# A change to a kernel

A Trainium2 kernel in Tile. Each change is traced through the code before it is run; then its result is given, and at the end why.

## The inputs

From the reference program:

~~~python
D_MODEL = 1024
BATCH = 1
SEQ = 512
DEPTH = 1
D_MIX = D_MODEL
D_ATTN = D_MIX // 2
D_LRU = D_MIX - D_ATTN
HEAD_DIM = 64
N_ATTN_HEADS = D_ATTN // HEAD_DIM
N_LRU_BLOCKS = 8
LRU_BLOCK = D_LRU // N_LRU_BLOCKS
CONV_WIDTH = 4
LRU_C = 8.0
Q_BLOCK = 128
N_GROUPS = 4
EXPERTS_PER_GROUP = 4
N_EXPERTS = N_GROUPS * EXPERTS_PER_GROUP
TOP_K_IN_GROUP = 2
D_EXPERT = D_MODEL // 2
LN_EPS = 1e-5
RMS_EPS = 1e-6
NEG_INF = -1e30
DEEPNORM_ALPHA = (2.0 * DEPTH) ** 0.25
DEEPNORM_BETA = (8.0 * DEPTH) ** -0.25
D_IN = 3 * D_ATTN + N_ATTN_HEADS + 2 * D_LRU
kernel_name = "fox_rglru_hmoe_adaln_deepnorm_block"
_first_inputs = setup_inputs
_narrow_inputs = setup_inputs
~~~

## The kernel

This version passes the check below. Parts that the changes do not touch are left out, as marked.

~~~python
from contextlib import ExitStack
import concourse.bass as bass
import concourse.tile as tile
from concourse import mybir
from concourse._compat import with_exitstack
from concourse.masks import make_identity
F32 = mybir.dt.float32
F32R = mybir.dt.float32r
BF = mybir.dt.bfloat16
I32 = mybir.dt.int32
AF = mybir.ActivationFunctionType
OP = mybir.AluOpType
AX = mybir.AxisListType
PSUM = bass.MemoryType.PSUM
DRAM = bass.MemoryType.DRAM
ET = mybir.EngineType
S = 512
D = 1024
NT = 4
NH = 8
NE = 16
DE = 512
NST = 2
CAPS = [128] * NST + [192, 160, 128, 112, 96, 96, 80, 80] + [64] * 6
XCAP = 64
SEQ = [0, 1, 10, 2, 4, 11, 3, 5, 12, 6, 7, 13, 8, 9, 14, 15]
NSLOT = 32
LOV = (1672,)
NPRE_ = 3
PG = (1,)
ALPHA = 2.0 ** 0.25
BIG = 8192
MAN = {ET.SP, ET.PE}
def TAIL(d):
    S, N, T, PV, oh, oe, L, SS, RT, RE, RL, UM, UMv, UA, UAv, SX = (d[k] for k in ("S_", "N_", "T_", "PV_", "oh", "oe", "L", "SS", "RT", "RE", "RL", "UM", "UMv", "UA", "UAv", "SX"))
    open_e3, ada11, ada2, ahead, pre_split, st = (d[k] for k in ("open_e3", "ada11", "ada2", "ahead", "pre_split", "st"))
    return [
        S[9], oh(3, 0), T[8], N[9], PV[7], oe(3, 0),
        S[10], oh(3, 1), T[9], N[10], PV[8], oe(3, 1), SS[2],
        oh(2, 0), L[3][0], T[10], PV[9], oe(2, 0), ada11,
        oh(2, 1), L[3][1], PV[10], SS[1], oe(2, 1), open_e3,
        oh(1, 0), L[3][2], L[2][0], SS[0], oe(1, 0), L[3][3], L[2][1], oh(1, 1), RT[3], oe(1, 1),
        RE[3], L[2][2], L[1][0], oh(0, 0), UM[3], RL[3], L[2][3], oe(0, 0), L[1][1], oh(0, 1), RT[2], RE[2],
        oe(0, 1), L[0][0], L[1][2], UA[3], L[0][1], RL[2], SX[3], UMv[2], L[0][2], L[1][3], UA[2], RT[1], RE[1],
        L[0][3], RT[0], RE[0], RL[1], UMv[1], UA[1], UM[0], SX[2], SX[1], ahead(3), ada2(11), UA[0],
        pre_split(0), pre_split(1), RL[0], SX[0],
    ]
@with_exitstack
def block_kernel(ctx, tc, x, c, w_ada, b_ada, w_in, b_f, conv_w, conv_b, w_rg, b_rg, w_ig, b_ig,
                 lru_lambda, g_attn, g_lru, w_out, ln1_g, ln1_b, w_grp, b_grp, w_exp, b_exp,
                 w_e_gate, w_e_up, w_e_down, ln2_g, ln2_b, out, dbg=None):
    nc = tc.nc
    V, A, G, T, SP = nc.vector, nc.scalar, nc.gpsimd, nc.tensor, nc.sync
    dbg = dbg or {}
    cnt = [0]
    def mark(n):
        if "_marks" in dbg:
            dbg["_marks"].append((nc.next_id(), n))
    def nm(p):
        cnt[0] += 1
        return f"{p}{cnt[0]}"
    cp = ctx.enter_context(tc.tile_pool(name="cp", bufs=1))
    tp = ctx.enter_context(tc.tile_pool(name="tp", bufs=10))
    sp_ = ctx.enter_context(tc.tile_pool(name="sp", bufs=4))
    pp = ctx.enter_context(tc.tile_pool(name="pp", bufs=8, space=PSUM))
    dp = ctx.enter_context(tc.tile_pool(name="dp", bufs=1, space=DRAM))
    ctx.enter_context(tc.manual_schedule(engines=MAN))
    def const(shape, dt, name):
        return cp.tile(shape, dt, name=name)
    def t2k(shape, dt=F32, name="t2k"):
        return tp.tile(shape, dt, tag="t2k", name=nm(name))
    def sm(shape, dt=F32, name="sm"):
        return sp_.tile(shape, dt, tag=name, name=nm(name))
    def ps(shape=(128, 512), dt=F32):
        return pp.tile(list(shape), dt, tag="ps", name=nm("ps"))
    def split(hi, lo, src):
        A.copy(hi, src)
        V.tensor_sub(lo, src, hi.bitcast(F32))
    def mm3(o, l, r, start, stop):
        T.matmul(o, l[0], r[0], start=start, stop=False)
        T.matmul(o, l[0], r[1], start=False, stop=False)
        T.matmul(o, l[1], r[0], start=False, stop=stop)
    def bcast_row(dram_row, n):
        return bass.AP(tensor=dram_row.tensor, offset=dram_row.offset, ap=[[0, 128], [1, n]])
    mark('constants')
    ident = const([128, 128], F32, "ident")
    make_identity(nc, ident)
    utri = t2k([128, 128], name="utri")
    G.memset(utri, 1.0)
    G.affine_select(utri, utri, pattern=[[1, 128]], compare_op=OP.is_gt, fill=0.0, base=0, channel_multiplier=-1)
    utrib = const([128, 128], BF, "utrib")
    V.tensor_copy(utrib, utri)
    onesb = const([128, 128], BF, "onesb")
    G.memset(onesb, 1.0)
    ones1 = const([128, 1], F32, "ones1")
    G.memset(ones1, 1.0)
    nhalf = const([128, 4], F32, "nhalf")
    G.memset(nhalf, -0.5)
    selp = const([128, 8], F32, "selp")
    V.tensor_add(selp, ident[:, 0:8], ident[:, 32:40])
    V.tensor_add(selp, selp, ident[:, 64:72])
    V.tensor_add(selp, selp, ident[:, 96:104])
    s4 = const([128, 1], F32, "s4")
    V.tensor_reduce(s4, ident[:, 0:97:32], axis=AX.X, op=OP.add)
    s5 = const([128, 128], F32, "s5")
    V.tensor_add(s5, s4.to_broadcast([128, 128]), ident[:, 1:2].to_broadcast([128, 128]))
    iota1 = t2k([128, 128], name="iota1")
    G.iota(iota1, pattern=[[1, 128]], base=1, channel_multiplier=0, allow_small_or_imprecise_dtypes=True)
    iota1b = const([128, 128], BF, "iota1b")
    V.tensor_copy(iota1b, iota1)
    cidx = const([128, NT, 2], BF, "cidx")
    G.iota(cidx[:, :, 0], pattern=[[0, NT]], base=0, channel_multiplier=1, allow_small_or_imprecise_dtypes=True)
    G.iota(cidx[:, :, 1], pattern=[[128, NT]], base=-BIG, channel_multiplier=0, allow_small_or_imprecise_dtypes=True)
    desc4 = const([128, 4], F32, "desc4")
    G.iota(desc4, pattern=[[-1, 4]], base=4, channel_multiplier=0, allow_small_or_imprecise_dtypes=True)
    desc16 = const([128, 16], F32, "desc16")
    G.iota(desc16, pattern=[[-1, 16]], base=16, channel_multiplier=0, allow_small_or_imprecise_dtypes=True)
    eio = const([128, 16], F32, "eio")
    G.iota(eio, pattern=[[1, 16]], base=0, channel_multiplier=0, allow_small_or_imprecise_dtypes=True)
    half = const([128, 1], F32, "half")
    V.tensor_single_scalar(half, ident[:, 0:1], 0.0, op=OP.mult)
    V.tensor_scalar(half[64:128], half[64:128], 1.0, None, op0=OP.add)
    keyb = const([128, 16], F32, "keyb")
    V.tensor_scalar(keyb, eio, -1.0, None, op0=OP.mult)
    for e in range(NST):
        V.tensor_scalar(keyb[:, e:e + 1], keyb[:, e:e + 1], 1e6 * (NST - e), None, op0=OP.add)
    NC_ = (S - min(CAPS)) // XCAP
    thr = const([128, 16, NC_], F32, "thr")
    p_ = 0
    while p_ < 16:
        n_ = 1
        while p_ + n_ < 16 and CAPS[p_ + n_] == CAPS[p_]:
            n_ += 1
        G.iota(thr[:, p_:p_ + n_, :], pattern=[[0, n_], [XCAP, NC_]], base=CAPS[p_], channel_multiplier=0,
               allow_small_or_imprecise_dtypes=True)
        p_ += n_
    mark('small parameters')
    c8 = t2k([8, 128], name="c8")
    SP.dma_start(c8, c.rearrange("o (k p) -> (o k) p", p=128))
    v64 = t2k([80, 128], name="v64")
    G.memset(v64[0:8], 0.0)
    A.dma_start(v64[8:24], b_ada[0, 0:2048].rearrange("(k p) -> k p", p=128))
    A.dma_start(v64[64:80], b_ada[0, 3072:5120].rearrange("(k p) -> k p", p=128))
    for r0, src in ((40, conv_b), (44, b_rg), (48, b_ig), (52, lru_lambda), (56, g_attn), (60, g_lru)):
        A.dma_start(v64[r0:r0 + 4], src.rearrange("o (k p) -> (o k) p", p=128))
# ... lines 146 to 151 left out
    ph = tc.alloc_tile_pool(name="ph", bufs=1, side="left")
    def m4(shape, dt, name="m4"):
        return ph.tile(shape, dt, tag="m4", bufs=6, name=nm(name))
    mh = [m4([128, 2, S], F32R, "mh") for _ in range(2)]
    ml = [m4([128, 2, S], F32R, "ml") for _ in range(2)]
    psel = tc.alloc_tile_pool(name="psel", bufs=1, side="left")
    identr = psel.tile([128, 128], F32R, name="identr")
# ... lines 159 to 162 left out
    mnegr = psel.tile([128, 128], F32R, name="mnegr")
    V.tensor_copy(mnegr, mneg)
    p0 = tc.alloc_tile_pool(name="p0", bufs=1, side="left")
    xt0 = [p0.tile([128, D], F32, name=f"x0{t}") for t in range(NT)]
    for t in range(NT):
        SP.dma_start(xt0[t], x[0, t * 128:(t + 1) * 128, :])
    rw = tc.alloc_tile_pool(name="rw", bufs=1, side="right")
    r1 = tc.alloc_tile_pool(name="r1", bufs=1, side="right")
    uh = r1.tile([128, 8, S], F32R, name="uh")
    ul = r1.tile([128, 8, S], F32R, name="ul")
    pz = tc.alloc_tile_pool(name="pz", bufs=1, side="right")
    NRW, NHL = 5, 4
    RAW = (rw, "raw", NRW)
    ring = [RAW] * NRW
    def raw(shape, name="raw", src=None):
        if src is None:
            src = ring[0]
            ring.append(ring.pop(0))
        pool, tag, n = src
        return pool.tile(shape, F32, tag=tag, bufs=n, name=nm(name))
    def hilo(shape):
        return (rw.tile(shape, F32R, tag="whi", bufs=NHL, name=nm("whi")),
                rw.tile(shape, F32R, tag="wlo", bufs=NHL, name=nm("wlo")))
# ... lines 186 to 198 left out
    hi_.__exit__(None, None, None)
    def ada_load(j, src=None):
        ws = []
        for kh in range(4):
            w = raw([128, 2, 512], "wa", src)
            SP.dma_start(w, w_ada[0, kh * 256:(kh + 1) * 256, j * 512:(j + 1) * 512].rearrange("(k p) n -> p k n", p=128))
            ws.append(w)
        return ws
    def ada_part(ws):
        mark("ada_part"+"-".join(str(z) for z in ()))
        p = ps()
        for k in range(8):
            kk = k % 4
            T.matmul(p[32 * kk:32 * kk + 32, :], cb[:, k, :], ws[k // 2][:, k % 2, :], start=k < 4, stop=k >= 4)
        part = t2k([128, 512], F32, "part")
        A.copy(part, p)
        return part
# ... lines 216 to 220 left out
    def ada_T(j, part):
        p = ps()
        for b in range(4):
            T.matmul(p[:, b:b + 1], part[:, b * 128:(b + 1) * 128], s4, start=True, stop=True)
        o, b0, dst, shift = (j % 2) * 4, *{0: (8, shT, True), 1: (16, sc1T, False), 3: (64, shfT, True), 4: (72, scfT, False)}[j // 2]
        if shift:
            V.tensor_add(dst[:, o:o + 4], p[:, 0:4], vt[:, b0 + o:b0 + o + 4])
        else:
            V.scalar_tensor_tensor(dst[:, o:o + 4], p[:, 0:4], 1.0, vt[:, b0 + o:b0 + o + 4], op0=OP.add, op1=OP.add)
    def rsqrt(dst, src, n=1):
        G.tensor_tensor(dst, src, nhalf[:, 0:n], op=OP.pow)
    def ln_stats(src):
        st = sm([128, 2, 6], name="st")
        for h in range(2):
            V.bn_stats(st[:, h, :], src[:, h * 512:(h + 1) * 512])
        mv = sm([128, 2], name="mv")
        V.bn_aggr(mv, st)
        ve = sm([128, 1], name="ve")
        V.tensor_scalar(ve, mv[:, 1:2], 1e-5, None, op0=OP.add)
        rs = sm([128, 1], name="rs")
        rsqrt(rs, ve)
        return mv[:, 0:1], rs
    mark('u = LN(x) * (1 + sc) +')
    xnT = p0.tile([128, 8, S], F32, name="xnT")
    def lnx(t):
        mark("lnx"+"-".join(str(z) for z in (t,)))
        mu, rs = ln_stats(xt0[t])
        V.tensor_scalar(xt0[t], xt0[t], mu, rs, op0=OP.subtract, op1=OP.mult)
        for g in range(2):
            p = ps([128, 4, 128])
            for b in range(4):
                T.transpose(p[:, b, :], xt0[t][:, (g * 4 + b) * 128:(g * 4 + b + 1) * 128], ident)
            (A.copy if g else V.tensor_copy)(xnT[:, g * 4:g * 4 + 4, t * 128:(t + 1) * 128], p)
    def win_load(c0):
        mark("win_load"+"-".join(str(z) for z in ()))
        r = raw([128, 8, 128], "wi")
        SP.dma_start(r, w_in[0, :, c0:c0 + 128].rearrange("(k p) n -> p k n", p=128))
        hl = hilo([128, 8, 128])
        A.copy(hl[0], r)
        (V if c0 in LOV else G if 1536 <= c0 else V).tensor_sub(hl[1], r, hl[0].bitcast(F32))
        return hl
# ... lines 262 to 266 left out
    def w_ahead():
        if len(whl) < len(wseq):
            whl.append(win_load(wseq[len(whl)]))
    pn = [0]
    def next_w():
        hl = whl[pn[0]]
        pn[0] += 1
        return hl
    u = (uh, ul)
    NPRE = NPRE_
    def u_half(g):
        for k in range(g * 4, g * 4 + 4):
            V.tensor_scalar(xnT[:, k, :], xnT[:, k, :], sc1T[:, k:k + 1], shT[:, k:k + 1], op0=OP.mult, op1=OP.add)
            A.copy(uh[:, k, :], xnT[:, k, :])
            (G if k in (5, 7) else V).tensor_sub(ul[:, k, :], xnT[:, k, :], uh[:, k, :].bitcast(F32))
    pre = []
    wf = p0.tile([128, 8, 32], F32, name="wf")
    A.dma_start(wf, w_in[0, :, 1536:1568].rearrange("(k p) n -> p k n", p=128))
    pfq = ps()
    def f_half(g):
        for k in range(4):
            T.matmul(pfq[32 * k:32 * k + 32, :], wf[:, g * 4 + k, :], xnT[:, g * 4 + k, :], start=g == 0, stop=g == 1)
    def proj_half(n, g):
        if g == 0:
            pre.append(ps())
        for k in range(g * 4, g * 4 + 4):
            mm3(pre[n], [w[:, k, :] for w in whl[n]], [w[:, k, :] for w in u], k == 0, k == 7)
    ws2 = ada_load(2, (pz, "pz", 4))
    ws0 = ada_load(0, RAW)
    w_ahead()
    ws3 = ada_load(3, (pz, "pz", 4))
    w_ahead()
    ws1 = ada_load(1, RAW)
    w_ahead()
    bdr = []
    for wsrc in (w_rg, w_ig):
# ... lines 303 to 307 left out
        bdr.append(r)
    part = ada_part(ws2)
    lnx(0)
    pst = ps()
# ... lines 312 to 316 left out
    lnx(3)
    part = ada_part(ws0)
    ada_T(0, part)
    u_half(0)
    f_half(0)
    proj_half(0, 0)
    ada_T(3, ada_part(ws3))
    ada_T(1, ada_part(ws1))
    u_half(1)
    for n in range(1, NPRE):
# ... lines 327 to 364 left out
    def proj():
        mark("proj"+"-".join(str(z) for z in ()))
        n = pn[0]
        hl = next_w()
        w_ahead()
        if n < NPRE:
            proj_half(n, 1)
            return pre[n]
        p = ps()
        for k in range(8):
            mm3(p, [w[:, k, :] for w in hl], [w[:, k, :] for w in u], k == 0, k == 7)
        return p
    rows = {}
    def ada_row1(j, src=None):
        part = ada_part(ada_load(j, src))
        G.dma_start(part[1:2, :], b_ada[0:1, j * 512:(j + 1) * 512])
        return part
    def ada_row2(j, part):
        mark("ada_row2"+"-".join(str(z) for z in (j,)))
        p = ps()
        T.matmul(p, s5, part, start=True, stop=True)
        o = slice((j % 2) * 512, (j % 2) * 512 + 512)
        if j < 6:
            V.tensor_scalar(gtm[:, o], p, 1.0, None, op0=OP.add)
        else:
            A.activation(gtf[:, o], p, AF.Identity, bias=1.0)
    gtm = psel.tile([128, D], F32, name="gtm")
    gtf = const([128, D], F32, "gtf")
    mark('fgate')
    sel = psel.tile([128, NH, 128], F32R, name="sel")
    V.tensor_copy(sel, selp.unsqueeze(2).to_broadcast([128, NH, 128]))
    ncum = psel.tile([128, S], F32R, name="ncum")
# ... lines 397 to 402 left out
    pl = tc.alloc_tile_pool(name="pl", bufs=1, side="left", reuse_waits="tile")
    bd = []
    def split_bd():
        for g, r in enumerate(bdr):
            hl = (pl.tile([128, 4, 128], F32R, name=f"bdh{g}"), pl.tile([128, 4, 128], F32R, name=f"bdl{g}"))
            split(hl[0], hl[1], r)
            bd.append(hl)
    la = pl.tile([128, 4, S], F32, name="la")
    lb = pl.tile([128, 4, S], F32, name="lb")
    lx = pl.tile([128, 4, S], F32, name="lx")
    def lru_conv(i, p):
        mark("lru_conv"+"-".join(str(z) for z in (i,)))
        xb = pl.tile([128, 3 + S], F32, tag="xb", bufs=2, name=nm("xb"))
# ... lines 416 to 432 left out
        A.activation(tr, pr, AF.Tanh, bias=hbr[:, i:i + 1], scale=0.5)
        ti = t2k([128, S], name="ti")
        A.activation(ti, pi, AF.Tanh, bias=hbr[:, 4 + i:5 + i], scale=0.5)
# ... lines 436 to 447 left out
        A.activation(fa, fa, AF.Ln, bias=1.0)
# ... lines 449 to 467 left out
    f_chain()
    parts = {}
    for i in range(2, 4):
        pg.append(proj())
        parts[2 + i] = ada_row1(2 + i)
    for i in range(4):
        A.activation(lb[:, i, :], lb[:, i, :], AF.Sqrt, scale=0.25)
# ... lines 475 to 485 left out
    def lru_ss():
        mark("lru_ss"+"-".join(str(z) for z in ()))
        for i in range(1, 4):
            G.tensor_add(lb[:, 0, :], lb[:, 0, :], lb[:, i, :])
        ssL = ps([128, 4])
        for t in range(NT):
            T.matmul(ssL[:, t:t + 1], lb[:, 0, t * 128:(t + 1) * 128], ones1, start=True, stop=True)
        V.tensor_scalar(rL, ssL, 1.0 / 512, 1e-6, op0=OP.mult, op1=OP.add)
        for t in range(NT):
            rsqrt(rL[:, t:t + 1], rL[:, t:t + 1])
# ... lines 496 to 498 left out
    def v_trans(g, vt_):
        mark("v_trans"+"-".join(str(z) for z in (g,)))
        p = ps([128, NT, 128])
        for t in range(NT):
            T.transpose(p[:, t, :], vt_[:, t * 128:(t + 1) * 128], ident)
        o = slice(g * 128, g * 128 + 128)
        split(vv[0][:, :, o], vv[1][:, :, o], p)
    for g in range(4):
        p = proj()
        if g == 1:
            lru_ss()
            pl.release()
            pa = tc.alloc_tile_pool(name="pa", bufs=1, side="left", reuse_waits="tile")
            vv = [pa.tile([128, NT, 512], F32R, name=f"v{j}") for j in range(2)]
# ... lines 513 to 517 left out
        if g < 2:
            ada_row2(4 + g, parts[4 + g])
        parts[6 + g] = ada_part(ada_load(6 + g))
        if g >= 2:
            ada_T(4 + g, parts[4 + g])
    qk = {}
    def qk_evac(i, n, p):
        mark("qk_evac"+"-".join(str(z) for z in (i,)))
        hl = [pa.tile([128, S], F32R, name=nm("qk")) for j in range(2)]
        if n == 0:
            A.mul(hl[0], p, 0.125)
            V.scalar_tensor_tensor(hl[1], p, 0.125, hl[0].bitcast(F32), op0=OP.mult, op1=OP.subtract)
        else:
            A.copy(hl[0], p)
            V.tensor_sub(hl[1], p, hl[0].bitcast(F32))
        qk[i, n] = hl
    qk_evac(0, 0, proj())
    v_trans(3, vT[3])
    ada_T(8, parts[8])
    qk_evac(0, 1, proj())
    ada_T(9, parts[9])
    scsh = dp.tile([2, D], F32, name="scsh")
    pst = ps()
    T.transpose(pst[0:16, 0:128], sfT, ident)
    sfr = t2k([16, 128], name="sfr")
    A.copy(sfr, pst[0:16, 0:128])
    G.dma_start(scsh.rearrange("a (k p) -> (a k) p", p=128), sfr)
    SP.dma_start(wr[:, :, 0:4], w_grp[0].rearrange("(k p) n -> p k n", p=128))
    SP.dma_start(wr[:, :, 4:20], w_exp[0].rearrange("(k p) n -> p k n", p=128))
    SP.dma_start(brow[:, 0:4], bcast_row(b_grp, 4))
    SP.dma_start(brow[:, 4:20], bcast_row(b_exp, 16))
    def fold_router():
        p = ps([128, 20])
        for k in range(8):
            T.matmul(p, shfT[:, k:k + 1].to_broadcast([128, 128]), wr[:, k, :], start=k == 0, stop=k == 7)
        V.tensor_add(brow, brow, p)
        V.tensor_mul(wr, wr, scfT.unsqueeze(2).to_broadcast([128, 8, 20]))
    st = {}
    def proj_chunks(i, n):
        def go(c):
            def f_():
                mark("proj_chunks"+"-".join(str(z) for z in (i,n,)))
                if c == 0:
                    st["hl"] = next_w()
                    w_ahead()
                    st["p"] = ps()
                hl, p = st["hl"], st["p"]
                for k in (2 * c, 2 * c + 1):
                    mm3(p, [w[:, k, :] for w in hl], [w[:, k, :] for w in u], k == 0, k == 7)
                if c == 3:
                    qk_evac(i, n, p)
            return f_
        return [go(c) for c in range(4)]
    def wo_raw(k):
        mark("wo_raw"+"-".join(str(z) for z in ()))
        r = raw([128, D], "wo", RAW)
        SP.dma_start(r, w_out[0, k * 128:(k + 1) * 128, :])
        (V if k % 2 else G).tensor_mul(r, r, gtm)
        return r
    def wo_fold(r, gcol):
        mark("wo_fold"+"-".join(str(z) for z in ()))
        hl = hilo([128, D])
        g = vt[:, gcol:gcol + 1]
        A.mul(hl[0], r, g)
        V.scalar_tensor_tensor(hl[1], r, g, hl[0].bitcast(F32), op0=OP.mult, op1=OP.subtract)
        return hl
    def load_wo(n, k0):
        def f_():
            st[n] = [wo_raw(k0 + k) for k in range(4)]
        return f_
    def fold_wo(n, gcol, ks):
        def f_():
            for k in ks:
                st[n][k] = wo_fold(st[n][k], gcol + k)
        return f_
    def open_e1():
        r1.release()
        st["e1"] = tc.alloc_tile_pool(name="e1", bufs=1, side="right", reuse_waits="tile")
        st["er"] = (st["e1"], "er", NE1)
        st["xt"] = [raw([128, D], "xt", st["er"]) for t in range(NT)]
        for t in range(NT):
            SP.dma_start(st["xt"][t], x[0, t * 128:(t + 1) * 128, :])
    def x_alpha(t):
        def f_():
            A.mul(X(t), X(t), ALPHA)
        return f_
    def X(t):
        return st["xt"][t]
    def lru_out(t, h):
        def f_():
            mark("lru_out"+"-".join(str(z) for z in (t,h,)))
            p = ps()
            for k in range(4):
                mm3(p, [m[k // 2][:, k % 2, t * 128:(t + 1) * 128] for m in (mh, ml)],
                    [w[:, h * 512:(h + 1) * 512] for w in st["woL"][k]], k == 0, k == 3)
            xs = X(t)[:, h * 512:(h + 1) * 512]
            return lambda: V.scalar_tensor_tensor(xs, p, rL[:, t:t + 1], xs, op0=OP.mult, op1=OP.add)
        return f_
    def ada1(j):
        def f_():
            parts[j] = ada_row1(j, st["er"])
        return f_
    def ada2(j):
        return lambda: ada_row2(j, parts[j])
    def load_rows():
        for n_, src in (("g1", ln1_g), ("b1", ln1_b), ("scf", scsh[1:2, :]), ("shf", scsh[0:1, :])):
            rowt[n_] = raw([128, D], n_, st["er"])
            SP.dma_start(rowt[n_], bcast_row(src, D))
    rowt = {}
    mark('expert weights')
    NE1, NE3, NE2 = 8, 8, 4
    wq = {}
    def e_src(e):
        for w in (w_e_gate, w_e_up):
            for g in range(4):
                if isinstance(e, int):
                    yield [128, 2, DE], w[0, e, g * 256:(g + 1) * 256, :].rearrange("(k p) n -> p k n", p=128)
                else:
                    yield [128, 2, DE], w[0, bass.ds(e, 1), g * 256:(g + 1) * 256, :].rearrange("o (k p) n -> p (o k) n", p=128)
        for g in range(4):
            if isinstance(e, int):
                yield [128, D], w_e_down[0, e, g * 128:(g + 1) * 128, :]
            else:
                yield [128, D], w_e_down[0, bass.ds(e, 1), g * 128:(g + 1) * 128, :].rearrange("o p n -> p (o n)")
    def e_split(r, eng=None):
        hl = hilo(list(r.shape))
        A.copy(hl[0], r)
        (eng or V).tensor_sub(hl[1], r, hl[0].bitcast(F32))
        return hl
    def e_load(e, n0=0, n1=12):
        mark("e_load"+"-".join(str(z) for z in ()))
        ws = []
        for shape, src in list(e_src(e))[n0:n1]:
            r = raw(shape, "er")
            SP.dma_start(r, src)
            ws.append(r)
        return ws
    mark('attention')
    u2d = dp.tile([S, D], F32, name="u2d")
    x2d = dp.tile([S, D], F32, name="x2d")
    lg = const([128, NT, 20], F32, "lg")
    rA = const([128, 4], F32, "rA")
    sqs, ats, prs, pts = {}, {}, {}, {}
    def n_pairs(qi):
        return (4, 2, 1, 1)[qi]
    def att_S(qi, i):
        mark("att_S"+"-".join(str(z) for z in (qi,i,)))
        ke, npr = (qi + 1) * 128, n_pairs(qi)
        qs = slice(qi * 128, ke)
        nmx = sm([128, 2, 4], name="nmx")
        ss = sm([128, 2, 4], name="ss")
        pr = [t2k([128, npr, ke], name="pr") for _ in range(2)]
        lg_ = [ps([128, npr, ke]) for _ in range(2)]
        for n in range(npr):
            for j in range(2):
                b = 64 * j
                o = lg_[j][:, n, :]
                ql = [q[b:b + 64, qs] for q in qk[i + n, 0]]
                kl = [k[b:b + 64, 0:ke] for k in qk[i + n, 1]]
                T.matmul(o, sel[b:b + 64, 2 * (i + n) + j, :], ncum[b:b + 64, 0:ke], start=True, stop=False)
                T.matmul(o, ql[0], kl[0], start=False, stop=False)
                T.matmul(o, ql[0], kl[1], start=False, stop=False)
                T.matmul(o, ql[1], kl[0], start=False, stop=False)
                T.matmul(lg_[j][:, n, qs], identr, mnegr, start=False, stop=True)
        for j in range(2):
            V.tensor_reduce(nmx[:, j, 0:npr], lg_[j], axis=AX.X, op=OP.max, negate=True)
        for n in range(npr):
            for j in range(2):
                A.activation(pr[j][:, n, :], lg_[j][:, n, :], AF.Exp, bias=nmx[:, j, n:n + 1], accum_out=ss[:, j, n:n + 1])
        prs[qi, i] = pr, ss
    def att_N(qi, i):
        mark("att_N"+"-".join(str(z) for z in (qi,i,)))
        pr, ss = prs[qi, i]
        rc = sm([128, 2, 4], name="rcs")
        npr = n_pairs(qi)
        V.reciprocal(rc[:, :, 0:npr], ss[:, :, 0:npr])
        for n in range(npr):
            for j in range(2):
                V.tensor_scalar(pr[j][:, n, :], pr[j][:, n, :], rc[:, j, n:n + 1], None, op0=OP.mult)
    def att_T(qi, i):
        mark("att_T"+"-".join(str(z) for z in (qi,i,)))
        pr = prs.pop((qi, i))[0]
        pts[qi, i] = []
        cols = [[(pr[j][:, q, :], kb) for j in range(2)] for q in range(n_pairs(qi)) for kb in range(qi + 1)]
        for k0 in range(0, len(cols), 2):
            cs = cols[k0:k0 + 2]
            p = ps([128, 2, 2, 128])
            for n, c in enumerate(cs):
                for j, (src, kb) in enumerate(c):
                    T.transpose(p[:, n, j, :], src[:, kb * 128:(kb + 1) * 128], ident)
            hl = [t2k([128, 2, 2, 128], F32R, "pt") for _ in range(2)]
            split(hl[0][:, 0:len(cs)], hl[1][:, 0:len(cs)], p[:, 0:len(cs)])
            pts[qi, i].append(hl)
    def att_PV(qi, i):
        mark("att_PV"+"-".join(str(z) for z in (qi,i,)))
        if i == 0:
            ats[qi] = m4([128, 2, 4, 128], F32R, "at")
            sqs[qi] = t2k([128, 4, 128], name="sq")
        npr = n_pairs(qi)
# ... lines 717 to 735 left out
    def att_ss(qi):
        mark("att_ss"+"-".join(str(z) for z in (qi,)))
        asq = ps([128, 1])
        for k in range(4):
            T.matmul(asq, sqs[qi][:, k, :], ones1, start=k == 0, stop=k == 3)
        V.tensor_scalar(rA[:, qi:qi + 1], asq, 1.0 / 512, 1e-6, op0=OP.mult, op1=OP.add)
        rsqrt(rA[:, qi:qi + 1], rA[:, qi:qi + 1])
# ... lines 743 to 750 left out
        A.activation(jk, src, AF.Square, bias=nmu, accum_out=vs)
# ... lines 752 to 756 left out
    def out_half(qi, h):
        def f_():
            mark("out_half"+"-".join(str(z) for z in (qi,h,)))
            p = ps()
            for k in range(4):
                mm3(p, (ats[qi][:, 0, k, :], ats[qi][:, 1, k, :]), [w[:, h * 512:(h + 1) * 512] for w in st["woA"][k]], k == 0, k == 3)
            xs = X(qi)[:, h * 512:(h + 1) * 512]
            osum[qi, h] = sm([128, 1], name=f"xsum{h}")
            return lambda: V.scalar_tensor_tensor(xs, p, rA[:, qi:qi + 1], xs, op0=OP.mult, op1=OP.add, accum_out=osum[qi, h])
        return f_
    def ln_sum(sums):
        nmu = sm([128, 1], name="nmu1")
        V.tensor_scalar(nmu, sums[0], sums[1], -1.0 / D, op0=OP.add, op1=OP.mult)
        return nmu
    def ln_sq(src, nmu):
        jk = t2k([128, D], BF, "jk")
        vs = sm([128, 1], name="vs1")
        A.activation(jk, src, AF.Square, bias=nmu, accum_out=vs)
        return vs
    def ln_rs(vs):
        rs = sm([128, 1], name="rs1")
        G.tensor_scalar(vs, vs, 1.0 / D, 1e-5, op0=OP.mult, op1=OP.add)
        rsqrt(rs, vs)
        return rs
    def out_ln(qi):
        mark("out_ln"+"-".join(str(z) for z in (qi,)))
        hs = [slice(h * 512, h * 512 + 512) for h in range(2)]
        d = {}
        def s1():
            nmu = ln_sum([osum[qi, 0], osum[qi, 1]])
            d["vs"] = ln_sq(X(qi), nmu)
            d["tmp"] = [t2k([128, 512], name="xg1") for _ in hs]
            for h, o in enumerate(hs):
                V.scalar_tensor_tensor(d["tmp"][h], X(qi)[:, o], nmu, rowt["g1"][:, o], op0=OP.add, op1=OP.mult)
            d["rs"] = ln_rs(d["vs"])
        def s2():
            d["s"] = [sm([128, 1], name=f"x1sum{h}") for h in range(2)]
            for h, o in enumerate(hs):
                V.scalar_tensor_tensor(X(qi)[:, o], d["tmp"][h], d["rs"], rowt["b1"][:, o], op0=OP.mult, op1=OP.add, accum_out=d["s"][h])
            if "x1" in dbg:
                G.dma_start(dbg["x1"][qi * 128:(qi + 1) * 128, :], X(qi))
        def s3():
            nmu = ln_sum(d["s"])
            d["vs"] = ln_sq(X(qi), nmu)
            d["rs"], d["nmu"] = ln_rs(d["vs"]), nmu
        def s4():
            u2s[qi] = m4([128, D], F32, "u2")
            for o in hs:
                V.tensor_scalar(u2s[qi][:, o], X(qi)[:, o], d["nmu"], d["rs"], op0=OP.add, op1=OP.mult)
        return [s1, s2, s3, s4]
    u2Ts = {}
    def route_T(qi):
        mark("route_T"+"-".join(str(z) for z in (qi,)))
        u2Ts[qi] = [ps([128, 4, 128]) for _ in range(2)]
        for b in range(8):
            T.transpose(u2Ts[qi][b // 4][:, b % 4, :], u2s[qi][:, b * 128:(b + 1) * 128], ident)
    def route_E(qi):
        for g in range(2):
            t = t2k([128, 4, 128], name="u2T")
            (V.tensor_copy if g and not qi else A.copy)(t, u2Ts[qi][g])
            u2Ts[qi][g] = t
    u2o = {}
    def u2_mul(qi, eng=None, dst=None):
        u2o[qi] = u2s[qi] if dst is None else dst
        (eng or G).tensor_mul(u2o[qi], u2s[qi], rowt["scf"])
    def u2_add(qi, eng=None):
        (eng or G).tensor_add(u2o[qi], u2o[qi], rowt["shf"])
        G.dma_start(u2d[qi * 128:(qi + 1) * 128, :], u2o[qi])
    def store_x(qi):
        A.mul(X(qi), X(qi), ALPHA)
        A.dma_start(x2d[qi * 128:(qi + 1) * 128, :], X(qi))
    ecol = const([16, 1], F32, "ecol")
    keybT = const([16, 1], F32, "keybT")
    def order_consts():
        G.iota(ecol, pattern=[[0, 1]], base=0, channel_multiplier=1, allow_small_or_imprecise_dtypes=True)
        G.tensor_scalar(keybT, ecol, -1.0, float(NST), op0=OP.mult, op1=OP.add)
        G.tensor_scalar(keybT, keybT, 0.0, 1e6, op0=OP.max, op1=OP.mult)
        G.tensor_sub(keybT, keybT, ecol)
    def route_L(qi):
        mark("route_L"+"-".join(str(z) for z in (qi,)))
        def f_():
            pl = ps([128, 20])
            for k in range(8):
                T.matmul(pl, u2Ts[qi][k // 4][:, k % 4, :], wr[:, k, :], start=k == 0, stop=k == 7)
            V.tensor_add(lg[:, qi, :], pl, brow)
        return f_
    queue = [(SEQ[0], k) for k in range(8)]
    for n, p in enumerate(SEQ):
        queue += [(q, k) for q in SEQ[n + 1:n + 2] for k in range(8)] + [(p, k) for k in range(8, 12)]
    eid = {p: p for p in range(NST)}
    def load_next(n=1):
        for _ in range(n):
            p, k = queue.pop(0)
            if p not in eid:
                eid[p] = SP.value_load(st["ordi"][0:1, p:p + 1], min_val=0, max_val=NE - 1)
            wq.setdefault(p, []).extend(e_load(eid[p], k, k + 1))
    def ahead(n):
        return lambda: load_next(n)
    def none():
        pass
    def ada11_load():
        st["w11"] = ada_load(11, RAW)
    def ada11():
        parts[11] = ada_part(st["w11"])
        A.dma_start(parts[11][1:2, :], b_ada[0:1, 11 * 512:12 * 512])
    L = {t: out_ln(t) for t in range(NT)}
    SS = [lambda t=t: att_ss(t) for t in range(NT)]
    fills = {
        3: [(proj_chunks(1, 0) + proj_chunks(1, 1), [], []),
            (proj_chunks(2, 0) + proj_chunks(2, 1) + [w_ahead, load_wo("woL", 4)], [], []),
            ([fold_wo("woL", 60, (0, 1))] + proj_chunks(3, 0) + [fold_wo("woL", 60, (2,))] + proj_chunks(3, 1),
             [open_e1, fold_wo("woL", 60, (3,))], []),
            ([], [x_alpha(0), lru_out(0, 0)], [])],
        2: [([lru_out(0, 1), load_wo("woA", 0), x_alpha(1)], [lru_out(1, 0)], []),
            ([x_alpha(2), x_alpha(3), lru_out(1, 1)], [lru_out(2, 0), ada1(10)], []),
            ([lru_out(2, 1), SS[3]], [lru_out(3, 0), load_rows], []),
            ([lru_out(3, 1)], [ada2(10), fold_router, fold_wo("woA", 56, range(4)), ada11_load], [])],
    }
    units = [(qi, i) for qi in (3, 2, 1, 0) for i in range(0, 4, n_pairs(qi))]
    ms = tc.manual_schedule(engines=MAN | {ET.Activation, ET.DVE, ET.Pool})
    ms.__enter__()
    order_consts()
    att_S(*units[0])
    att_N(*units[0])
    for n, (qi, i) in enumerate(units[:8]):
        post = []
        for f_ in fills[qi][i][0]:
            post.append(f_())
        att_S(*units[n + 1])
        for f_ in post:
            if f_:
                f_()
        post = []
        for f_ in fills[qi][i][1]:
            post.append(f_())
        for f_ in fills[qi][i][2]:
            f_()
        att_T(qi, i)
        att_N(*units[n + 1])
        if n:
            att_PV(*units[n - 1])
        for f_ in post:
            if f_:
                f_()
    mark('tail')
    S_, N_, T_, PV_ = ([lambda f=f, u=u: f(*u) for u in units] for f in (att_S, att_N, att_T, att_PV))
    OH = {(t, h): out_half(t, h) for t in range(NT) for h in range(2)}
    ev = {}
    def oh(t, h):
        def f_():
            ev[t, h] = OH[t, h]()
        return f_
    def oe(t, h):
        return lambda: ev.pop((t, h))()
    RT = [lambda t=t: route_T(t) for t in range(NT)]
    RE = [lambda t=t: route_E(t) for t in range(NT)]
    RL = [route_L(t) for t in range(NT)]
    UM = [lambda t=t: u2_mul(t, V if t < 1 else G, None if t else m4([128, D], F32, "u2o")) for t in range(NT)]
    UMv = [lambda t=t: u2_mul(t, V) for t in range(NT)]
    UA, UAv = ([lambda t=t, e=e: u2_add(t, e) for t in range(NT)] for e in (G, V))
    SX = [lambda t=t: store_x(t) for t in range(NT)]
    def open_e3():
        pa.release()
        psel.release()
        st["er3"] = tc.alloc_tile_pool(name="er3", bufs=1, side="left", reuse_waits="tile")
        st["e2p"] = tc.alloc_tile_pool(name="e2", bufs=1, side="left", reuse_waits="tile")
        st["xg"] = [st["e2p"].tile([128, D], F32, name=f"xg{j}") for j in range(3)]
        for t_ in st["xg"]:
            G.memset(t_, 0.0)
        ring[:] = [RAW] * NRW + [(st["er3"], "er3", NE3)] * NE3 + [(st["e2p"], "er2", NE2)] * NE2 + [st["er"]] * NE1
        load_next(17)
    hl0 = []
    def pre_split(g):
        return lambda: hl0.append(e_split(wq[0][g]))
    for f_ in TAIL(locals()):
        f_()
    er3, e2p, xg = st["er3"], st["e2p"], st["xg"]
    mark('routing')
    prt = tc.alloc_tile_pool(name="prt", bufs=1, side="right", reuse_waits="tile")
    def rt(shape, name, dt=F32):
        return prt.tile(shape, dt, name=nm(name))
    def bc(ap, shape, ax):
        return ap.unsqueeze(ax).to_broadcast(shape)
    gl = lg[:, :, 0:4]
    el = lg[:, :, 4:20]
    s44, s416 = [128, NT, 4], [128, NT, 16]
    gm = rt([128, NT], "gm")
    V.tensor_reduce(gm, gl, axis=AX.X, op=OP.max)
    def first_max(val, mx, shape, desc, name, op=OP.is_equal):
        eq = prt.tile(shape, F32, tag="fq", bufs=1, name=nm("fq"))
        V.tensor_tensor(eq, val, bc(mx, shape, 2), op=OP.is_ge)
        V.tensor_mul(eq, eq, bc(desc, shape, 1))
        fm_ = rt([128, NT], name + "m")
        V.tensor_reduce(fm_, eq, axis=AX.X, op=OP.max)
        oh = rt(shape, name + "o")
        V.tensor_tensor(oh, eq, bc(fm_, shape, 2), op=op)
        return oh
    other = first_max(gl, gm, s44, desc4, "g", OP.not_equal)
    em = rt(s416, "em")
    s444 = [128, NT, 4, 4]
    V.scalar_tensor_tensor(em.rearrange("p t (g j) -> p t g j", g=4), bc(other, s444, 3), -1e30,
                           el.rearrange("p t (g j) -> p t g j", g=4), op0=OP.mult, op1=OP.add)
    m1 = rt([128, NT], "m1")
    V.tensor_reduce(m1, em, axis=AX.X, op=OP.max)
    oh1 = first_max(em, m1, s416, desc16, "e1")
    em2 = rt(s416, "em2")
    V.scalar_tensor_tensor(em2, oh1, -3e30, em, op0=OP.mult, op1=OP.add)
    m2 = rt([128, NT], "m2")
    V.tensor_reduce(m2, em2, axis=AX.X, op=OP.max)
    oh2 = first_max(em2, m2, s416, desc16, "e2")
    mkb = rt(s416, "mkb", BF)
    V.tensor_add(mkb, oh1, oh2)
    ppos = ps([128, NT, 16])
    for t in range(NT):
        T.matmul(ppos[:, t, :], utrib, mkb[:, t, :], start=True, stop=t == 0)
        for t0 in range(t):
            T.matmul(ppos[:, t, :], onesb, mkb[:, t0, :], start=False, stop=t0 == t - 1)
    pcnt = ps([128, 16])
    for t in range(NT):
        T.matmul(pcnt, onesb, mkb[:, t, :], start=t == 0, stop=t == NT - 1)
    posb = rt(s416, "posb", BF)
    V.scalar_tensor_tensor(posb, ppos, 1.0, mkb, op0=OP.add, op1=OP.mult)
    def weights():
        gd = rt(s44, "gd")
        V.tensor_tensor(gd, gl, bc(gm, s44, 2), op=OP.subtract)
        gx = rt(s44, "gx")
        A.activation(gx, gd, AF.Exp)
        gw = rt([128, NT], "gw")
        V.tensor_reduce(gw, gx, axis=AX.X, op=OP.add)
        dd = rt([128, NT], "dd")
        V.tensor_sub(dd, m2, m1)
        A.activation(dd, dd, AF.Exp)
        den = rt([128, NT], "den")
        V.tensor_scalar(den, dd, 1.0, None, op0=OP.add)
        V.tensor_mul(den, den, gw)
        wk = [rt([128, NT], f"wk{k}") for k in range(2)]
        V.reciprocal(wk[0], den)
        V.tensor_mul(wk[1], wk[0], dd)
        wm = rt(s416, "wm")
        V.tensor_mul(wm, oh1, bc(wk[0], s416, 2))
        w2_ = rt(s416, "w2_")
        V.tensor_mul(w2_, oh2, bc(wk[1], s416, 2))
        V.tensor_add(wm, wm, w2_)
        return wm
    def weight_parts(w):
        wb = rt([128, NT, 16, 3], "wb", BF)
        r_ = rt(s416, "wr_")
        V.tensor_copy(wb[:, :, :, 0], w)
        V.tensor_sub(r_, w, wb[:, :, :, 0])
        V.tensor_copy(wb[:, :, :, 1], r_)
        V.tensor_sub(r_, r_, wb[:, :, :, 1])
        V.tensor_copy(wb[:, :, :, 2], r_)
        return wb
    pc = ps([16, 1])
    for t in range(NT):
        T.matmul(pc, mkb[:, t, :], onesb[:, 0:1], start=t == 0, stop=t == NT - 1)
    cntT = rt([16, 1], "cntT")
    pm = rt([16, 16], "pm")
    pos = rt(s416, "pos")
    def order():
        mark("order"+"-".join(str(z) for z in ()))
        V.tensor_copy(cntT, pc)
        keyT = rt([16, 1], "keyT")
        V.scalar_tensor_tensor(keyT, cntT, 16.0, keybT, op0=OP.mult, op1=OP.add)
        key = rt([16, 16], "key")
        V.scalar_tensor_tensor(key, pcnt[0:16, :], 16.0, keyb[0:16, :], op0=OP.mult, op1=OP.add)
        V.scalar_tensor_tensor(pos, ppos, 1.0, mkb, op0=OP.add, op1=OP.mult)
        rank = rt([16, 1], "rank")
        V.scalar_tensor_tensor(key, key, keyT, ones1[0:16, :].to_broadcast([16, 16]), op0=OP.is_gt, op1=OP.mult, accum_out=rank)
        V.tensor_scalar(pm, eio[0:16, :], rank, None, op0=OP.is_equal)
    def spread(col):
        p = ps([128, 16])
        T.matmul(p, col.to_broadcast([16, 128]), pm, start=True, stop=True)
        return p
    def by_expert(src):
        pT = ps([16, NT, 128])
        for t in range(NT):
            T.transpose(pT[:, t, :], src[:, t, :], ident)
        sT = t2k([16, NT, 128], name="sT")
        A.copy(sT, pT)
        return sT
    def by_position(sT):
        p = ps(s416)
        for t in range(NT):
            T.matmul(p[:, t, :], sT[:, t, :], pm, start=True, stop=True)
        return p
# ... lines 1043 to 1046 left out
    def ix_tile():
        return sp_.tile([128, 2], I32, tag="ixp", bufs=10, name=nm("ix"))
    def next_xg():
        gcount[0] += 1
        return xg[gcount[0] % 3]
    def idx_mm(oh):
        pi = ps([128, 1])
        for t in range(NT):
            for j in range(2):
                T.matmul(pi, oh[t], cidx[:, t, j:j + 1], start=t + j == 0, stop=t + j == NT)
        return pi
    def tok(dst, pi):
        V.tensor_scalar(dst, pi, float(BIG), None, op0=OP.add)
    def w_slots(oh, wt):
        pw = ps([128, 3])
        for t in range(NT):
            T.matmul(pw, oh[t], wt(t), start=t == 0, stop=t == NT - 1)
        w = sp_.tile([128, 1], F32, tag="wsl", bufs=10, name=nm("wsl"))
        V.tensor_reduce(w, pw, axis=AX.X, op=OP.add)
        return w
    def gather(g, ix, n):
        G.indirect_dma_start(out=g[0:n, :], out_offset=None, in_=u2d,
                             in_offset=bass.IndirectOffsetOnAxis(ap=ix[0:n, 0:1], axis=0),
                             bounds_check=S - 1, oob_is_err=False)
    def small_ix(pi):
        ix = ix_tile()
        c1 = sm([128, 1], name="c1")
        tok(c1, pi)
        V.tensor_copy(ix[:, 0:1], c1)
        V.scalar_tensor_tensor(ix[:, 1:2], c1, 2.0, half, op0=OP.mult, op1=OP.add)
        return ix
    def e_index(p):
        mark("e_index"+"-".join(str(z) for z in (p,)))
        res = []
        if CAPS[p] == 64:
            oh = t2k([128, NT, 2, 64], BF, "oh")
            V.tensor_tensor(oh, iota1b[:, 0:64].unsqueeze(1).unsqueeze(1).to_broadcast([128, NT, 2, 64]),
                            posb[:, :, p].unsqueeze(2).unsqueeze(2).to_broadcast([128, NT, 2, 64]), op=OP.is_equal)
            ohs = [oh[:, t, :, :].rearrange("p a b -> p (a b)") for t in range(NT)]
            ix = small_ix(idx_mm(ohs))
            g = next_xg()
            gather(g, ix, 64)
            return [(ix, g, ohs)]
        for c_ in range((CAPS[p] + 127) // 128):
            src = posb[:, :, p]
            if c_:
                src = sm([128, NT], BF, "posc")
                V.tensor_scalar(src, posf[0][:, :, p], -128.0 * c_, None, op0=OP.add)
            oh = t2k([128, NT, 128], BF, "oh")
            V.tensor_tensor(oh, bc(iota1b, [128, NT, 128], 1), bc(src, [128, NT, 128], 2), op=OP.is_equal)
            ohs = [oh[:, t, :] for t in range(NT)]
            ix = ix_tile()
            tok(ix[:, 0:1], idx_mm(ohs))
# ... lines 1100 to 1103 left out
    def e_w(p, gs, wb):
        return [w_slots(g[2], lambda t: wb[:, t, p, :]) for g in gs]
    def e_xt(p, gs):
        mark("e_xt"+"-".join(str(z) for z in (p,)))
# ... lines 1108 to 1126 left out
    def small_half(ws, xT, w0):
        p = ps([128, 256])
        for k in range(8):
            for h in range(2):
                T.matmul(p[64 * h:64 * h + 64, :], xT[:, k, :], ws[w0 + k // 2][:, k % 2, h * 256:(h + 1) * 256],
                         start=k == 0, stop=k == 7)
        return p
    def small_ht(hh):
        pt = ps([128, 2, 128])
        for j in range(2):
            T.transpose(pt[:, j, :], hh[:, j * 128:(j + 1) * 128], ident)
        hT = t2k([128, 2, 128], name="xhT")
        A.copy(hT, pt)
        return hT
    def small_down(ws, hT, ix, w):
        py = ps()
        for k in range(4):
            for h in range(2):
                T.matmul(py[64 * h:64 * h + 64, :], hT[:, k % 2, (k // 2) * 64:(k // 2) * 64 + 64],
                         ws[8 + k][:, h * 512:(h + 1) * 512], start=k == 0, stop=k == 3)
        y = m4([128, 512], F32, "yx")
        for h in range(2):
            r = slice(64 * h, 64 * h + 64)
            V.scalar_tensor_tensor(y[r, :], py[r, :], w[r, :], gtf[r, h * 512:(h + 1) * 512], op0=OP.mult, op1=OP.mult)
        G.indirect_dma_start(out=x2h, out_offset=bass.IndirectOffsetOnAxis(ap=ix[:, 1:2], axis=0), in_=y, in_offset=None,
                             bounds_check=2 * S - 1, oob_is_err=False, compute_op=OP.add)
    def e_half(p, xT, w0):
        mark("e_half"+"-".join(str(z) for z in (p,)))
        if CAPS[p] == 64:
            return [small_half(wq[p], xT[0], w0)]
        acc = [ps() for _ in xT]
        for g in range(4):
            hl = hl0[g] if (p, w0) == (0, 0) and g < len(hl0) else e_split(wq[p][w0 + g], G if g in PG else None)
            for o, xc_ in zip(acc, xT):
                for kk in range(2):
                    k = g * 2 + kk
                    mm3(o, [a[:, k, :] for a in xc_], [a[:, kk, :] for a in hl], k == 0, k == 7)
        return acc
    def e_act(pgs, pus):
        mark("e_act"+"-".join(str(z) for z in ()))
        res = []
        for pg, pu in zip(pgs, pus):
            n = pg.shape[1]
            sg = t2k([128, n], name="sg")
            A.activation(sg, pg, AF.Silu)
            V.tensor_mul(sg, sg, pu)
            res.append(sg)
        return res
# ... lines 1175 to 1216 left out
    pord = spread(ecol)
    st["ordi"] = ordi = rt([128, 16], "ordi", I32)
    V.tensor_copy(ordi, pord)
    pposP = by_position(posT)
# ... lines 1221 to 1229 left out
    for n, p in enumerate(SEQ):
        nxt = SEQ[n + 1] if n + 1 < NE else None
        lst = SEQ[n - 1]
        while len(wq.get(p, ())) < 12:
            load_next()
        pg = e_half(p, xT, 0)
        if n == 0:
# ... lines 1237 to 1253 left out
        if n == 1:
# ... lines 1255 to 1259 left out
            NF = 16 * NC_
# ... lines 1261 to 1272 left out
    for src in (ln2_g, ln2_b):
        pool, tag, n = ring.pop(0)
        rowt2.append(pool.tile([128, D], F32, tag=tag, bufs=n, name=nm("row2")))
        SP.dma_start(rowt2[-1], bcast_row(src, D))
    g2, b2 = rowt2
    nlp = nc.values_load(nxs[0:1, 0:1], min_val=0, max_val=NSLOT)
    with tc.For_i(0, nlp, 1) as it:
# ... lines 1280 to 1302 left out
        for j in range(3):
            V.tensor_copy(xw[:, :, j], xr)
            if j < 2:
                V.tensor_sub(xr, xr, xw[:, :, j])
        oh = t2k([128, NT, 2, 64], BF, "xoh")
        V.tensor_tensor(oh, iota1b[:, 0:64].unsqueeze(1).unsqueeze(1).to_broadcast([128, NT, 2, 64]),
                        xp.unsqueeze(2).unsqueeze(2).to_broadcast([128, NT, 2, 64]), op=OP.is_equal)
        ohs = [oh[:, t, :, :].rearrange("p a b -> p (a b)") for t in range(NT)]
        ix = small_ix(idx_mm(ohs))
        w = w_slots(ohs, lambda t: xw[:, t, :])
        gather(xgx, ix, 64)
        xTx = e_xt(NE - 1, [(ix, xgx, ohs)])[0]
# ... lines 1315 to 1322 left out
    def fin1(t):
        mark("fin1"+"-".join(str(z) for z in (t,)))
        nmu = sm([128, 1], name="nmu2")
        jk = t2k([128, D], BF, "jk")
        A.activation(jk, ys[t], AF.Identity, scale=-1.0 / D, accum_out=nmu)
        vs = ln_sq(ys[t], nmu)
        for o in hs:
            V.scalar_tensor_tensor(ys[t][:, o], ys[t][:, o], nmu, g2[:, o], op0=OP.add, op1=OP.mult)
        return ln_rs(vs)
    def fin2(t, rs):
        mark("fin2"+"-".join(str(z) for z in (t,)))
        y = ys[t]
        for o in hs:
            V.scalar_tensor_tensor(y[:, o], y[:, o], rs, b2[:, o], op0=OP.mult, op1=OP.add)
            SP.dma_start(out[0, t * 128:(t + 1) * 128, o], y[:, o])
# ... lines 1338 to 1342 left out
    fin2(NT - 1, fs[NT - 1])
    e2p.release()
    er3.release()
    ph.release()
    prt.release()
    st["e1"].release()
    rw.release()
_INS = ["x", "c", "w_ada", "b_ada", "w_in", "b_f", "conv_w", "conv_b", "w_rg", "b_rg", "w_ig", "b_ig", "lru_lambda",
        "g_attn", "g_lru", "w_out", "ln1_g", "ln1_b", "w_grp", "b_grp", "w_exp", "b_exp", "w_e_gate", "w_e_up",
        "w_e_down", "ln2_g", "ln2_b"]
_OUTS = [((1, S, D), "float32")]
def kernel(**inputs):
# ... lines 1355 to 1359 left out
    for name in _INS:
        a = _np.ascontiguousarray(inputs[name])
        arrays[f"in_{name}_dram"] = a
        args.append(nc.dram_tensor(f"in_{name}_dram", a.shape, mybir.dt.from_np(a.dtype), kind="ExternalInput").ap())
    for i, (shape, dtype) in enumerate(_OUTS):
        dt = mybir.dt.from_np(_np.dtype(dtype))
        args.append(nc.dram_tensor(f"out_{i}_dram", shape, dt, kind="ExternalOutput").ap())
# ... lines 1367 to 1371 left out
~~~

## The check

Each version is built for the chip and then run in the instruction-level simulator with its race detector on. The run must end, and the outputs must be finite and agree with the reference within bounds. A version can fail by a data race, a semaphore race, a deadlock, NaN or inf, wrong values, a read of memory that it has not written, or a refusal by the build. The simulator fills memory that was never written with NaN and refuses most reads of bytes that still belong to an earlier tile. Tile gives a tile its slot at its first write; tiles of one tag take their slots in the order in which the code first writes them, while other ready work may be reordered; a deadlock over slots is found when the kernel is built.

## Change 1, to the kernel above

~~~diff
--- before.py
+++ after.py
@@ -33,17 +33,17 @@
 MAN = {ET.SP, ET.PE}
 def TAIL(d):
     S, N, T, PV, oh, oe, L, SS, RT, RE, RL, UM, UMv, UA, UAv, SX = (d[k] for k in ("S_", "N_", "T_", "PV_", "oh", "oe", "L", "SS", "RT", "RE", "RL", "UM", "UMv", "UA", "UAv", "SX"))
-    open_e3, ada11, ada2, ahead, pre_split, st = (d[k] for k in ("open_e3", "ada11", "ada2", "ahead", "pre_split", "st"))
+    open_e3, ada1, ada2, ahead, pre_split = (d[k] for k in ("open_e3", "ada1", "ada2", "ahead", "pre_split"))
     return [
         S[9], oh(3, 0), T[8], N[9], PV[7], oe(3, 0),
         S[10], oh(3, 1), T[9], N[10], PV[8], oe(3, 1), SS[2],
-        oh(2, 0), L[3][0], T[10], PV[9], oe(2, 0), ada11,
+        oh(2, 0), L[3][0], T[10], PV[9], oe(2, 0),
         oh(2, 1), L[3][1], PV[10], SS[1], oe(2, 1), open_e3,
         oh(1, 0), L[3][2], L[2][0], SS[0], oe(1, 0), L[3][3], L[2][1], oh(1, 1), RT[3], oe(1, 1),
         RE[3], L[2][2], L[1][0], oh(0, 0), UM[3], RL[3], L[2][3], oe(0, 0), L[1][1], oh(0, 1), RT[2], RE[2],
-        oe(0, 1), L[0][0], L[1][2], UA[3], L[0][1], RL[2], SX[3], UMv[2], L[0][2], L[1][3], UA[2], RT[1], RE[1],
-        L[0][3], RT[0], RE[0], RL[1], UMv[1], UA[1], UM[0], SX[2], SX[1], ahead(3), ada2(11), UA[0],
-        pre_split(0), pre_split(1), RL[0], SX[0],
+        ada1(10), ada1(11), ahead(5), oe(0, 1), L[0][0], L[1][2], UA[3], L[0][1], RL[2], SX[3], UMv[2], L[0][2], L[1][3], UA[2], RT[1], RE[1],
+        L[0][3], ada2(10), RT[0], ada2(11), RE[0], RL[1], UMv[1], UA[1], UM[0], SX[2], SX[1], ahead(3), RL[0], UA[0],
+        pre_split(0), pre_split(1), SX[0],
     ]
 @with_exitstack
 def block_kernel(ctx, tc, x, c, w_ada, b_ada, w_in, b_f, conv_w, conv_b, w_rg, b_rg, w_ig, b_ig,
@@ -613,12 +613,6 @@
             xs = X(t)[:, h * 512:(h + 1) * 512]
             return lambda: V.scalar_tensor_tensor(xs, p, rL[:, t:t + 1], xs, op0=OP.mult, op1=OP.add)
         return f_
-    def ada1(j):
-        def f_():
-            parts[j] = ada_row1(j, st["er"])
-        return f_
-    def ada2(j):
-        return lambda: ada_row2(j, parts[j])
     def load_rows():
         for n_, src in (("g1", ln1_g), ("b1", ln1_b), ("scf", scsh[1:2, :]), ("shf", scsh[0:1, :])):
             rowt[n_] = raw([128, D], n_, st["er"])
@@ -854,11 +848,17 @@
         return lambda: load_next(n)
     def none():
         pass
+    def ada10_load():
+        st["w10"] = ada_load(10, st["er"])
     def ada11_load():
         st["w11"] = ada_load(11, RAW)
-    def ada11():
-        parts[11] = ada_part(st["w11"])
-        A.dma_start(parts[11][1:2, :], b_ada[0:1, 11 * 512:12 * 512])
+    def ada1(j):
+        def f_():
+            parts[j] = ada_part(st[f"w{j}"])
+            A.dma_start(parts[j][1:2, :], b_ada[0:1, j * 512:(j + 1) * 512])
+        return f_
+    def ada2(j):
+        return lambda: ada_row2(j, parts[j])
     L = {t: out_ln(t) for t in range(NT)}
     SS = [lambda t=t: att_ss(t) for t in range(NT)]
     fills = {
@@ -868,9 +868,9 @@
              [open_e1, fold_wo("woL", 60, (3,))], []),
             ([], [x_alpha(0), lru_out(0, 0)], [])],
         2: [([lru_out(0, 1), load_wo("woA", 0), x_alpha(1)], [lru_out(1, 0)], []),
-            ([x_alpha(2), x_alpha(3), lru_out(1, 1)], [lru_out(2, 0), ada1(10)], []),
+            ([x_alpha(2), x_alpha(3), lru_out(1, 1)], [lru_out(2, 0), ada10_load], []),
             ([lru_out(2, 1), SS[3]], [lru_out(3, 0), load_rows], []),
-            ([lru_out(3, 1)], [ada2(10), fold_router, fold_wo("woA", 56, range(4)), ada11_load], [])],
+            ([lru_out(3, 1)], [fold_router, fold_wo("woA", 56, range(4)), ada11_load], [])],
     }
     units = [(qi, i) for qi in (3, 2, 1, 0) for i in range(0, 4, n_pairs(qi))]
     ms = tc.manual_schedule(engines=MAN | {ET.Activation, ET.DVE, ET.Pool})
@@ -923,8 +923,8 @@
         st["xg"] = [st["e2p"].tile([128, D], F32, name=f"xg{j}") for j in range(3)]
         for t_ in st["xg"]:
             G.memset(t_, 0.0)
-        ring[:] = [RAW] * NRW + [(st["er3"], "er3", NE3)] * NE3 + [(st["e2p"], "er2", NE2)] * NE2 + [st["er"]] * NE1
-        load_next(17)
+        ring[:] = [(st["er3"], "er3", NE3)] * NE3 + [(st["e2p"], "er2", NE2)] * NE2 + [RAW] * NRW + [st["er"]] * NE1
+        load_next(12)
     hl0 = []
     def pre_split(g):
         return lambda: hl0.append(e_split(wq[0][g]))
~~~

### Trace

1. Hunks, in order.
 - TAIL unpacking: `st` and `ada11` go; `ada1` comes in.
 - TAIL list: `ada11` leaves the row ending `oe(2, 0)`. `ada1(10), ada1(11), ahead(5)` are inserted before `oe(0, 1)`, after `RT[2], RE[2]`. `ada2(10)` and `ada2(11)` go round `RT[0]`. `RL[0]` moves ahead of `UA[0]` and the two `pre_split` calls. This touches PE order, `ps` banks, tag `t2k` and the SP load order.
 - The old `ada1`/`ada2` closures are removed. The old `ada1(j)` did the load and the matmuls in one call.
 - New `ada10_load` (four tiles of tag `er`), generic `ada1(j)` (matmuls, copy, ACT-queue bias row) and `ada2`.
 - Fills: `ada1(10)` becomes `ada10_load` at (2,1); `ada2(10)` leaves (2,3).
 - `open_e3`: the ring starts with er3 and er2, RAW afterwards; `load_next(17)` becomes `load_next(12)`.

2. Names. `TAIL(locals())` is called in the kernel body, where `ada1`, `ada2`, `ahead`, `open_e3` and `pre_split` are all bound. `st["w10"]` is set in fill (2,1) and `st["w11"]` in fill (2,3), both before the tail runs. `ada1(10)` is not called in the fills any more, so defining it after `load_rows` is harmless. Closed by `st["w10"] = ada_load(10, st["er"])`.

3. Load counts. Before: 17 + `ahead(3)` = 20. After: 12 + 5 + 3 = 20. The ring gives 8 er3, 4 er2, 5 RAW, then 3 of `er`. The five RAW loads come after `ada1(11)` in the code, and the `w11` readers are that call's matmuls, so four RAW slots come free there. The fifth holds nothing live once `fold_wo("woA", 56, range(4))` has read the woA raws. This ordering is consistent in itself.

4. `ada_row2(10, ...)`: `j % 2` = 0 gives `gtf[:, 0:512]`, and 11 gives `gtf[:, 512:1024]`. Both halves are written before `small_down` reads `gtf`. `s5` and `gtf` are `const`, so `psel.release()` in `open_e3` does not take them. The bias row goes into `parts[j][1:2, :]` from the ACT queue after `A.copy(part, p)`, and `T.matmul(p, s5, part, ...)` reads it later; Tile tracks all three accesses. Matmul operands are SBUF F32 into PSUM, as the engine requires. `cb`, read by `ada_part`, is allocated in unprinted lines, so its pool is not judged here.

5. Tag `er`, by slots. `NE1, NE3, NE2 = 8, 8, 4`, so pool `e1` gives tag `er` 8 slots. Writes in code order:
 - `open_e1` at fill (3,2): four `xt` tiles, loaded by SP. Slots 1 to 4.
 - fill (2,1), `ada10_load`: `ada_load(10, st["er"])` makes four tiles [128, 2, 512], each written by `SP.dma_start(w, ...)`. Slots 5 to 8. All eight are taken.
 - fill (2,2), `load_rows`: `raw([128, D], n_, st["er"])` for `g1`, `b1`, `scf`, `shf`. Tiles 9 to 12, each first written by an SP DMA.
 Since `n_pairs(2)` is 1, the units of qi = 2 are i = 0, 1, 2, 3, and (2,1) does precede (2,2).

6. Question: what frees a slot for `g1`? Candidates are the four `xt` tiles and the four `w10` tiles.
 - `xt`: X(3) is read and written by `oh(3, ..)`/`oe(3, ..)`, by `L[3]` and last by `SX[3]` (`A.mul(X(qi), ...)` and the store). The others last at least to their own `SX`. All the `SX` entries are late in TAIL.
 - `w10`: its only readers are the matmuls in `ada_part(st["w10"])`. In the old code these were issued in fill (2,1) itself, because `ada_row1` loaded and multiplied at once, so slots 5 to 8 were freed by matmuls that stand ahead of `load_rows` in the code and need none of its rows. In the new code they belong to `ada1(10)`, which follows `RT[2], RE[2]` in TAIL.
 So `g1` can only get a slot after `ada1(10)` on PE or after an `SX` entry.

7. Question: does anything before `ada1(10)` on PE need `g1`? `L[3][0]` is `s1` of `out_ln(3)`, and contains `V.scalar_tensor_tensor(d["tmp"][h], X(qi)[:, o], nmu, rowt["g1"][:, o], ...)`. It fills `d["tmp"]`. `L[3][1]` reads that into X(3) together with `rowt["b1"]`; `L[3][2]` takes its statistics; `L[3][3]` writes `u2s[3]`. `RT[3]` then does `T.transpose(u2Ts[qi][b // 4]..., u2s[qi]...)` on PE. TAIL order is `L[3][0]`, ..., `L[3][3]`, `L[2][1]`, `oh(1, 1)`, `RT[3]`, ..., `RT[2]`, `RE[2]`, `ada1(10)`.

8. Question: may PE run the `ada1(10)` matmuls ahead of `RT[3]`? `MAN = {ET.SP, ET.PE}` and `ms = tc.manual_schedule(engines=MAN | {ET.Activation, ET.DVE, ET.Pool})` put PE, SP, ACT, DVE and Pool under manual schedule through the tail, so PE instructions keep code order. The Trainium skill's TensorE page says that the queue's reorder window only pulls LDWEIGHTS ahead and that MATMULs stay in program order; a transpose is itself a MATMUL. The answer is no.

9. The cycle, closed:
 - SP load of `g1` waits for a slot of `er`, which the `w10` release gives;
 - the release waits for the `ada1(10)` matmuls on PE;
 - these stand behind `RT[3]` on PE;
 - `RT[3]` waits for `u2s[3]` from `L[3][3]` on DVE;
 - `L[3][3]` stands behind `L[3][0]`, which reads `g1`.
 The other exit, `SX[3]`, writes X(3) after `L[3]` has used it, so it also stands behind `L[3][0]`; `SX[2]`, `SX[1]` and `SX[0]` come later still on ACT. No slot can be freed first.

10. Could `g1` come from another pool or a ninth slot? `load_rows` passes `st["er"]` explicitly, so `ring` plays no part, and `bufs=n` is 8. `NE1` is unchanged. Four xt, four w10 and one row make nine live tiles for eight slots. The cycle stands.

11. Remaining places. `ada11_load` in fill (2,3) puts four RAW tiles on SP behind the blocked rows, which only adds waiters. At the final `ahead(3)` tiles of `er` would be free after `SX[3]`, `SX[2]` and `SX[1]`, but that point is never reached. `RL[0]` moved before `pre_split` reads `u2Ts[0]` after `RE[0]`, which is sound.

12. Weighing. Steps 5 to 9 give a wait cycle that holds on every schedule, since both the PE order and the eight slots are fixed, and slot deadlocks are found when the kernel is built. Nothing earlier in the change produces a race or a bad value. The forecast is a deadlock over tag `er`, with `load_rows` waiting for slots that `ada1(10)` would free.

Verdict before the run: it deadlocks (chance of passing: 3 in 100).

### Result

The version deadlocked.

~~~text
DeadlockException: Deadlock detected!
Tile g1404_2099 (needed by I-2100, InstDMACopy from kernel.py::619) is waiting for a slot of tag 'er' of pool 'e1' (bufs=8); all of that tag's slots are held by wa381_1998, wa382_2000, wa383_2002, wa384_2004, xt324_1720, xt325_1721, xt326_1722, xt327_1723.
If the tiles on a line above must be live at the same time, raise bufs= for their tag or give some of them another tag.
  line 1367, in kernel: with tile.TileContext(nc) as tc:
~~~

## Trying a fix

Steps 5 to 9 found it: g1404_2099 is load_rows' g1; wa381_1998 to wa384_2004 are w10, xt324_1720 to xt327_1723 the xt tiles, filling er's 8 slots. The w10 tiles need other storage; er2 has four slots idle until ada1(10), so that its matmuls can stay late.

~~~diff
--- before.py
+++ after.py
@@ -42,5 +42,5 @@
         oh(1, 0), L[3][2], L[2][0], SS[0], oe(1, 0), L[3][3], L[2][1], oh(1, 1), RT[3], oe(1, 1),
         RE[3], L[2][2], L[1][0], oh(0, 0), UM[3], RL[3], L[2][3], oe(0, 0), L[1][1], oh(0, 1), RT[2], RE[2],
-        ada1(10), ada1(11), ahead(5), oe(0, 1), L[0][0], L[1][2], UA[3], L[0][1], RL[2], SX[3], UMv[2], L[0][2], L[1][3], UA[2], RT[1], RE[1],
+        ada1(10), ada1(11), ahead(9), oe(0, 1), L[0][0], L[1][2], UA[3], L[0][1], RL[2], SX[3], UMv[2], L[0][2], L[1][3], UA[2], RT[1], RE[1],
         L[0][3], ada2(10), RT[0], ada2(11), RE[0], RL[1], UMv[1], UA[1], UM[0], SX[2], SX[1], ahead(3), RL[0], UA[0],
         pre_split(0), pre_split(1), SX[0],
@@ -850,5 +850,5 @@
         pass
     def ada10_load():
-        st["w10"] = ada_load(10, st["er"])
+        st["w10"] = ada_load(10, (st["e2p"], "er2", NE2))
     def ada11_load():
         st["w11"] = ada_load(11, RAW)
@@ -869,5 +869,5 @@
             ([], [x_alpha(0), lru_out(0, 0)], [])],
         2: [([lru_out(0, 1), load_wo("woA", 0), x_alpha(1)], [lru_out(1, 0)], []),
-            ([x_alpha(2), x_alpha(3), lru_out(1, 1)], [lru_out(2, 0), ada10_load], []),
+            ([x_alpha(2), x_alpha(3), lru_out(1, 1)], [lru_out(2, 0)], []),
             ([lru_out(2, 1), SS[3]], [lru_out(3, 0), load_rows], []),
             ([lru_out(3, 1)], [fold_router, fold_wo("woA", 56, range(4)), ada11_load], [])],
@@ -925,5 +925,6 @@
             G.memset(t_, 0.0)
         ring[:] = [(st["er3"], "er3", NE3)] * NE3 + [(st["e2p"], "er2", NE2)] * NE2 + [RAW] * NRW + [st["er"]] * NE1
-        load_next(12)
+        ada10_load()
+        load_next(8)
     hl0 = []
     def pre_split(g):
~~~

Tag er now holds four xt and four row tiles, exactly 8. The w10 loads wait only for the space of pa and psel, whose readers precede ada1(10). Eight expert loads fill er3; the next nine follow ada1(10) and ada1(11), which free er2 and RAW. The count stays 8 + 9 + 3 = 20, before any load needs ordi. The remaining risk is the pool of cb, in a left-out line, and the changed ring order in left-out code. Chance of passing: 86 in 100.

The patched version passed the check.

The pass confirms that `er` is no longer overfilled and that the 8 + 9 + 3 loads fit; it was not run on a chip. The patch cures the fault. It gives up the early `w10` load and four of the twelve expert loads in `open_e3`. "four slots idle until ada1(10)" is false of the failing version, where `load_next(12)` fills `er2`; nor is pool space the w10 loads' "only" wait: SP order holds them behind `w11`.

## Why change 1 failed

The rule that decides the case is in the check's text and the message: a tile gets a slot of its tag at its first write, and waits until one is free. That PE keeps code order follows from `manual_schedule`. Before the change, `ada1(10)` loaded and multiplied in one fill, ahead of `load_rows`, so its four slots were freed by work that needed none of the rows.

On a chip. The build stops while the instructions are being ordered, so no program exists and nothing reaches a chip.

The trace in hindsight. Steps 5 to 9 decided it, and they hold. Step 3's total of 20 stays in the patched version, split otherwise. Its remark that five RAW loads can follow `ada1(11)` was not reached in the first build; the patched version makes the same five there and passed. Step 4 left the pool of `cb` open; the patched version reads `cb` after `psel.release()` without a complaint from the check. No second fault showed.

To carry over. When a load is split from the matmuls that consume it and those are moved later, count the live tiles of its tag at each later allocation against its `bufs`. Where they exceed it, check that some slot is freed by work that does not itself depend on the waiting tile, directly or by standing behind its users on an engine that keeps code order.
